# A change to a kernel

A Trainium2 kernel in Tile. Each change is traced through the code before it is run; then its result is given, and at the end why.

## The reference

~~~python
import math
import jax, jax.numpy as jnp
from jax import lax
import numpy as np
D_MODEL = 1024
BATCH = 1
SEQ = 512
DEPTH = 2
DEC_BATCH = 8
DEC_SEQ = 4
PAST_LEN = 4096
PAGE_SIZE = 128
N_RET_HEADS = 4
HD_QK = 128
HD_V = 256
D_RET_QK = N_RET_HEADS * HD_QK
D_RET_V = N_RET_HEADS * HD_V
D_CONV = 1024
CONV_W = 3
D_FF = 2816
CHUNK = 128
ROPE_BASE = 10000.0
NORM_EPS = 1e-6
N_NORMS = 6
IN_SIZES = (D_RET_QK, D_RET_QK, D_RET_V, D_RET_V, D_CONV, D_CONV, D_CONV, 2 * D_MODEL)
N_IN = sum(IN_SIZES)
kernel_name = "retention_shortconv_gated_hybrid_step"
def rmsnorm(x, g):
    xf = x.astype(jnp.float32)
    y = xf * lax.rsqrt(jnp.mean(xf * xf, axis=-1, keepdims=True) + NORM_EPS)
    return (y * g.astype(jnp.float32)).astype(x.dtype)
def head_rmsnorm(x):
    xf = x.astype(jnp.float32)
    return (xf * lax.rsqrt(jnp.mean(xf * xf, axis=-1, keepdims=True) + NORM_EPS)).astype(x.dtype)
def swiglu(x, w_up, w_down):
    gate, up = jnp.split(x @ w_up, 2, axis=-1)
    return (jax.nn.silu(gate) * up) @ w_down
def rotary(x, pos):
    d = x.shape[-1]
    half = d // 2
    inv_freq = ROPE_BASE ** (-(jnp.arange(half, dtype=jnp.float32) * 2.0 / d))
    ang = pos.astype(jnp.float32)[:, None] * inv_freq[None, :]
    cos = jnp.cos(ang)[None, :, None, :]
    sin = jnp.sin(ang)[None, :, None, :]
    xf = x.astype(jnp.float32)
    x1, x2 = xf[..., :half], xf[..., half:]
    return jnp.concatenate([x1 * cos - x2 * sin, x2 * cos + x1 * sin], axis=-1).astype(x.dtype)
def log_gammas():
    gam = 1.0 - jnp.exp(jnp.linspace(math.log(1.0 / 32), math.log(1.0 / 512), N_RET_HEADS, dtype=jnp.float32))
    return jnp.log(gam)
def retention(q, k, v, s0):
    B, T, H, _ = q.shape
    C = math.gcd(T, CHUNK)
    n = T // C
    lg = log_gammas()
    idx = jnp.arange(C, dtype=jnp.float32)
    diff = idx[:, None] - idx[None, :]
    dmat = jnp.where(diff[None] >= 0, jnp.exp(jnp.maximum(diff, 0.0)[None] * lg[:, None, None]), 0.0)
    xi = jnp.exp((idx[:, None] + 1.0) * lg[None, :])[None, :, :, None]
    zeta = jnp.exp((C - 1.0 - idx)[:, None] * lg[None, :])[None, :, :, None]
    g_chunk = jnp.exp(C * lg)[None, :, None, None]
    def to_chunks(t):
        return t.astype(jnp.float32).reshape(B, n, C, H, t.shape[-1]).transpose(1, 0, 2, 3, 4)
    def step(s, blk):
        qc, kc, vc = blk
        scores = jnp.einsum('bihd,bjhd->bhij', qc, kc) * dmat[None]
        inner = jnp.einsum('bhij,bjhe->bihe', scores, vc)
        cross = jnp.einsum('bihd,bhde->bihe', qc, s) * xi
        s_new = g_chunk * s + jnp.einsum('bjhd,bjhe->bhde', kc * zeta, vc)
        return s_new, inner + cross
    s_fin, o = lax.scan(step, s0.astype(jnp.float32), (to_chunks(q), to_chunks(k), to_chunks(v)))
    o = o.transpose(1, 0, 2, 3, 4).reshape(B, T, H, HD_V)
    return o.astype(v.dtype), s_fin.astype(s0.dtype)
def short_conv(a, buf, w):
    T = a.shape[1]
    full = jnp.concatenate([buf.astype(a.dtype), a], axis=1)
    z = sum(w[i] * full[:, i:i + T] for i in range(CONV_W))
    return z, full[:, -(CONV_W - 1):]
def mixer(u, pos, s0, buf0, w_in, conv_w, w_ret_out, w_conv_out, w_o):
    B, T, _ = u.shape
    proj = u @ w_in
    cuts = [int(c) for c in np.cumsum(IN_SIZES)[:-1]]
    q, k, v, g, bg, cg, xc, gates = jnp.split(proj, cuts, axis=-1)
    q = rotary(q.reshape(B, T, N_RET_HEADS, HD_QK), pos)
    k = rotary(k.reshape(B, T, N_RET_HEADS, HD_QK), pos) * (HD_QK ** -0.5)
    v = v.reshape(B, T, N_RET_HEADS, HD_V)
    o, s_new = retention(q, k, v, s0)
    o = head_rmsnorm(o).reshape(B, T, D_RET_V)
    o_ret = (jax.nn.silu(g) * o) @ w_ret_out
    z, buf_new = short_conv(cg * xc, buf0, conv_w)
    o_conv = (bg * z) @ w_conv_out
    gate_r, gate_c = jnp.split(jax.nn.sigmoid(gates), 2, axis=-1)
    merged = gate_r * o_ret + gate_c * o_conv
    return merged @ w_o, s_new, buf_new
def layer(x, pos, s0, buf0, norms, w_ffn1_up, w_ffn1_down, w_in, conv_w, w_ret_out, w_conv_out, w_o,
          w_ffn2_up, w_ffn2_down):
    h = x + 0.5 * rmsnorm(swiglu(rmsnorm(x, norms[0]), w_ffn1_up, w_ffn1_down), norms[1])
    m, s_new, buf_new = mixer(rmsnorm(h, norms[2]), pos, s0, buf0, w_in, conv_w, w_ret_out, w_conv_out, w_o)
    h = h + rmsnorm(m, norms[3])
    h = h + 0.5 * rmsnorm(swiglu(rmsnorm(h, norms[4]), w_ffn2_up, w_ffn2_down), norms[5])
    return h, s_new, buf_new
def setup_inputs(seed: int = 0) -> dict:
    key = jax.random.key(seed)
    ks = jax.random.split(key, 16)
    f32 = jnp.float32
    def nrm(k, shape, scale):
        return jax.random.normal(k, shape, f32) * scale
    return {
        "x_prompt": nrm(ks[0], (BATCH, SEQ, D_MODEL), 1.0),
        "x_sample": nrm(ks[1], (DEC_BATCH, DEC_SEQ, D_MODEL), 1.0),
        "state_ret": nrm(ks[2], (DEPTH, DEC_BATCH, N_RET_HEADS, HD_QK, HD_V), 1.0),
        "state_conv": nrm(ks[3], (DEPTH, DEC_BATCH, CONV_W - 1, D_CONV), 0.5),
        "norms": 1.0 + nrm(ks[4], (DEPTH, N_NORMS, D_MODEL), 0.05),
        "w_ffn1_up": nrm(ks[5], (DEPTH, D_MODEL, 2 * D_FF), D_MODEL ** -0.5),
        "w_ffn1_down": nrm(ks[6], (DEPTH, D_FF, D_MODEL), D_FF ** -0.5),
        "w_in": nrm(ks[7], (DEPTH, D_MODEL, N_IN), D_MODEL ** -0.5),
        "conv_w": nrm(ks[8], (DEPTH, CONV_W, D_CONV), CONV_W ** -0.5),
        "w_ret_out": nrm(ks[9], (DEPTH, D_RET_V, D_MODEL), D_RET_V ** -0.5),
        "w_conv_out": nrm(ks[10], (DEPTH, D_CONV, D_MODEL), D_CONV ** -0.5),
        "w_o": nrm(ks[11], (DEPTH, D_MODEL, D_MODEL), D_MODEL ** -0.5),
        "w_ffn2_up": nrm(ks[12], (DEPTH, D_MODEL, 2 * D_FF), D_MODEL ** -0.5),
        "w_ffn2_down": nrm(ks[13], (DEPTH, D_FF, D_MODEL), D_FF ** -0.5),
    }
def reference(x_prompt, x_sample, state_ret, state_conv, norms, w_ffn1_up, w_ffn1_down, w_in, conv_w,
              w_ret_out, w_conv_out, w_o, w_ffn2_up, w_ffn2_down):
    pos_p = jnp.arange(SEQ, dtype=jnp.int32)
    pos_s = PAST_LEN + jnp.arange(DEC_SEQ, dtype=jnp.int32)
    yp, ys = x_prompt, x_sample
    sp_list, bp_list, ss_list, bs_list = [], [], [], []
    for l in range(DEPTH):
        params = (norms[l], w_ffn1_up[l], w_ffn1_down[l], w_in[l], conv_w[l], w_ret_out[l], w_conv_out[l],
                  w_o[l], w_ffn2_up[l], w_ffn2_down[l])
        s0_p = jnp.zeros((BATCH, N_RET_HEADS, HD_QK, HD_V), x_prompt.dtype)
        b0_p = jnp.zeros((BATCH, CONV_W - 1, D_CONV), x_prompt.dtype)
        yp, sp, bp = layer(yp, pos_p, s0_p, b0_p, *params)
        ys, ss, bs = layer(ys, pos_s, state_ret[l], state_conv[l], *params)
        sp_list.append(sp); bp_list.append(bp); ss_list.append(ss); bs_list.append(bs)
    ret_state_prompt = jnp.stack(sp_list)
    conv_state_prompt = jnp.stack(bp_list)
    ret_state_sample = jnp.stack(ss_list)
    conv_state_sample = jnp.stack(bs_list)
    return (yp, ys, ret_state_prompt, conv_state_prompt, ret_state_sample, conv_state_sample)
_drawn_inputs = setup_inputs
def setup_inputs(seed=0):
    import zlib
    import numpy as np
    out = dict(_drawn_inputs(seed))
    spreads = {}
    factors = {}
    for name, (base, spread) in spreads.items():
        noise = np.random.default_rng([zlib.crc32(name.encode()), seed]).standard_normal(out[name].shape)
        drawn = base * np.exp(spread * noise) if base else spread * noise
        out[name] = __import__('jax').numpy.asarray(drawn.astype(out[name].dtype))
    for name, factor in factors.items():
        out[name] = (out[name] * factor).astype(out[name].dtype)
    return out
~~~

## The kernel

This version passes the check below. Parts that the changes do not touch are left out, as marked.

~~~python
import math
from contextlib import ExitStack
import numpy as np
import concourse.bass as bass
import concourse.tile as tile
from concourse import mybir
F32 = mybir.dt.float32
F32R = mybir.dt.float32r
AF = mybir.ActivationFunctionType
ALU = mybir.AluOpType
DM = 1024
SEQ = 512
# ... lines 13 to 16 left out
NT = SEQ + NS
HALF = NT // 2
# ... lines 19 to 21 left out
DV = 256
DFF = 2816
P = 128
KT = DM // P
FT = DFF // P
PARTS = [(0, 8), (8, 15), (15, 22)]
EPS = 1e-6
QK_SCALE = DQK ** -0.5
C_COS, C_SIN, C_XI, C_DM = 0, 544, 1088, 1600
C_ID, C_SEL = 2112, 2240
C_ZETA, C_ZS, C_MS, C_MB, C_NEG = 2368, 2372, 2388, 2516, 2524
C_END = 2528
I_Q, I_K, I_V, I_G, I_BG, I_CG, I_XC, I_GR, I_GC = 0, 4, 8, 16, 24, 32, 40, 48, 56
RAW_BUFS = 3
HL_BUFS = 6
LOOK = 4
U_BUFS = 47
T_BUFS = 12
TAIL = 5
# ... lines 41 to 49 stand in the diff
    gam = np.float32(1.0) - np.exp(lin.astype(np.float64)).astype(np.float32)
    return np.log(gam.astype(np.float64)).astype(np.float32)
def f32exp(x):
    return np.exp(x.astype(np.float32).astype(np.float64)).astype(np.float32)
def constant_table():
    c = np.zeros((P, C_END), np.float32)
    half = DQK // 2
    inv = np.power(np.float32(10000.0), -(np.arange(half, dtype=np.float32) * np.float32(2.0) / np.float32(DQK)))
    pos = np.concatenate([np.arange(SEQ), np.tile(PAST + np.arange(TS), NB)]).astype(np.float32)
    ang = (pos[:, None] * inv[None, :].astype(np.float32)).astype(np.float32).astype(np.float64)
    cos, sin = np.cos(ang).astype(np.float32).T, np.sin(ang).astype(np.float32).T
    c[:half, C_COS:C_COS + NT] = cos
    c[half:, C_COS:C_COS + NT] = cos
    c[:half, C_SIN:C_SIN + NT] = sin
    c[half:, C_SIN:C_SIN + NT] = -sin
    lg = log_gammas()
# ... lines 66 to 84 left out
class Job:
    def __init__(self, w, mv, evac, before=None, after=None):
        self.w, self.mv, self.evac, self.before, self.after = w, mv, evac, before, after
class Trunk:
    def __init__(self, ctx, tc, a):
# ... lines 90 to 93 left out
        self.wp = ctx.enter_context(tc.tile_pool(name="wts", bufs=1))
        self.pp = ctx.enter_context(tc.tile_pool(name="psum", bufs=1, space=bass.MemoryType.PSUM))
        self.uid = 0
        self.jobs = []
        self.n_loaded = self.n_prepped = 0
        self.raw, self.hl = {}, {}
# ... lines 100 to 106 left out
    def t(self, s, dt=F32):
        return self.tp.tile([P, HALF], dt, tag="t", name=self.name(s))
    def ps(self):
        return self.pp.tile([P, 512], F32, tag="mm", bufs=4, name=self.name("mm"))
    def misc(self):
        return self.pp.tile([P, 512], F32, tag="misc", bufs=4, name=self.name("misc"))
    def c(self, at, n, rows=P):
        return self.const[:rows, at:at + n]
    def hs(self, half):
        return slice(half * HALF, (half + 1) * HALF)
    def load(self, upto):
        while self.n_loaded < min(upto, len(self.jobs)):
            w = self.jobs[self.n_loaded].w
            n = w.shape[1]
            r = self.wp.tile([P, 1024], F32, tag="raw", bufs=RAW_BUFS, name=self.name("raw"))
            self.nc.sync.dma_start(out=r[:, :n], in_=w)
            self.raw[self.n_loaded] = (r, n)
            self.n_loaded += 1
    def prep_hi(self):
        i = self.n_prepped
        self.load(i + 1)
        r, n = self.raw.pop(i)
        hi = self.wp.tile([P, 1024], F32R, tag="whi", bufs=HL_BUFS, name=self.name("whi"))
        lo = self.wp.tile([P, 1024], F32R, tag="wlo", bufs=HL_BUFS, name=self.name("wlo"))
        self.nc.scalar.activation(out=hi[:, :n], in_=r[:, :n], func=AF.Copy)
        self.hl[i] = (hi, lo)
        self.n_prepped += 1
        def prep_lo(eng):
            eng.tensor_tensor(out=lo[:, :n], in0=r[:, :n], in1=hi[:, :n].bitcast(F32), op=ALU.subtract)
            self.load(i + 1 + RAW_BUFS)
        return prep_lo
    def prep(self, upto):
        while self.n_prepped < min(upto, len(self.jobs)):
            self.prep_hi()(self.nc.vector)
    def mm(self, ps, w, x, start, stop):
        self.nc.tensor.matmul(out=ps[:, :HALF], lhsT=w, rhs=x, start=start, stop=stop)
    def step(self, i, k, nk, mv, banks):
        hi, lo = self.hl[i]
        ks = slice(k * P, (k + 1) * P)
        xh, xl = mv
        for half, ps in banks:
            self.mm(ps, hi[:, ks], xh[:, self.hs(half)], k == 0, False)
            self.mm(ps, hi[:, ks], xl[:, self.hs(half)], False, False)
        for half, ps in banks:
            self.mm(ps, lo[:, ks], xh[:, self.hs(half)], False, k == nk - 1)
        self.clock += 3 * len(banks) * 0.1157
    def run(self, i):
        j = self.jobs[i]
        self.prep(i + 1 + LOOK)
        if j.before:
            j.before()
        mv = j.mv()
        banks = [(0, self.ps()), (1, self.ps())]
        for k, m in enumerate(mv):
            self.step(i, k, len(mv), m, banks)
            self.tick()
        for half, ps in banks:
            self.evac(j, half, ps)
        if j.after:
            j.after()
    def evac(self, j, half, ps):
        rest = j.evac(half, ps)
        if rest:
            rest()
    def tick(self, drain=False):
        while self.side and (drain or self.clock - self.side_at >= self.side[0][0]):
            self.side.pop(0)[1]()
    def square_sum(self, acc, half, src, f, later=None):
        nc = self.nc
        if f == 0:
            nc.scalar.activation(out=acc[:, self.hs(half)], in_=src, func=AF.Square)
# ... lines 178 to 180 left out
        a = acc[:, self.hs(half)]
        if f < KT - 1:
            nc.gpsimd.tensor_tensor(out=a, in0=a, in1=q, op=ALU.add)
            return
        def last():
            nc.vector.scalar_tensor_tensor(out=a, in0=q, scalar=EPS * DM / P, in1=a, op0=ALU.add, op1=ALU.add)
        if later is None:
            last()
        else:
            later.append(last)
    def urgent(self):
        return self.tc.high_priority(offset=URGENT)
    def rstd(self, acc, half, out, d):
        nc = self.nc
        ps = self.misc()
        nc.tensor.matmul(out=ps[:, :HALF], lhsT=self.ones, rhs=acc[:, self.hs(half)], start=True, stop=True)
        self.clock += 0.457
        y, q = self.t("y0"), self.t("yq")
        with self.urgent():
            nc.scalar.activation(out=y, in_=ps[:, :HALF], func=AF.Abs_reciprocal_sqrt, scale=1.0 / d)
            nc.scalar.activation(out=q, in_=y, func=AF.Square)
            nc.vector.scalar_tensor_tensor(out=q, in0=ps[:, :HALF], scalar=-0.5 / d, in1=q, op0=ALU.mult, op1=ALU.mult)
            nc.vector.scalar_tensor_tensor(out=out[:, self.hs(half)], in0=q, scalar=1.5, in1=y, op0=ALU.add, op1=ALU.mult)
    def split(self, hi, lo, x, sl):
        self.nc.scalar.activation(out=hi[:, sl], in_=x[:, sl], func=AF.Copy)
        self.nc.vector.tensor_tensor(out=lo[:, sl], in0=x[:, sl], in1=hi[:, sl].bitcast(F32), op=ALU.subtract)
    def gain(self, l, n, f):
        return self.par[:, (l * 6 + n) * KT + f:(l * 6 + n) * KT + f + 1]
    def ffn_jobs(self, ph):
# ... lines 210 to 212 left out
        jobs = []
        ph["y"] = {}
        for pi, (p0, p1) in enumerate(PARTS):
            hh = {}
            def pair(i, hh=hh):
                st = {}
                def mv():
                    return list(zip(ph["xh"], ph["xl"]))
                def ev_gate(half, ps):
                    g = st[half] = self.t("sg")
                    nc.vector.tensor_tensor(out=g, in0=ps[:, :HALF], in1=ph["r"][:, self.hs(half)], op=ALU.mult)
                    return lambda: nc.scalar.activation(out=g, in_=g, func=AF.Silu)
                def ev_up(half, ps):
                    if half == 0:
                        hh[i] = (self.u("hh", F32R), self.u("hl", F32R))
                    s = self.hs(half)
                    t = self.t("tu")
                    nc.vector.tensor_tensor(out=t, in0=ps[:, :HALF], in1=ph["r"][:, s], op=ALU.mult)
                    hi, lo = hh[i]
                    def rest():
                        nc.vector.tensor_tensor(out=t, in0=t, in1=st[half], op=ALU.mult)
                        nc.scalar.activation(out=hi[:, s], in_=t, func=AF.Copy)
                        nc.vector.tensor_tensor(out=lo[:, s], in0=t, in1=hi[:, s].bitcast(F32), op=ALU.subtract)
                    return rest
                return [Job(up[l, n, i], mv, ev_gate), Job(up[l, n, FT + i], mv, ev_up)]
            for i in range(p0, p1):
                jobs += pair(i)
            def dn(m, pi=pi, p0=p0, p1=p1, hh=hh):
                last = pi == len(PARTS) - 1
                def mv():
                    return [hh[i] for i in range(p0, p1)]
                def ev(half, ps):
                    s = self.hs(half)
                    if pi == 0:
                        if half == 0:
                            ph["y"][m] = self.u("y")
                        nc.scalar.activation(out=ph["y"][m][:, s], in_=ps[:, :HALF], func=AF.Copy)
                    else:
                        y = ph["y"][m][:, s]
                        nc.vector.tensor_tensor(out=y, in0=ps[:, :HALF], in1=y, op=ALU.add)
                        if last:
                            self.y_stats(ph, m, half)
                return Job(down[l, n, m, :, p0 * P:p1 * P], mv, ev)
            jobs += [dn(m) for m in range(KT)]
        return jobs
    def y_stats(self, ph, m, half):
        if m == 0 and half == 0:
            ph["yacc"] = self.u("yacc")
        later = ph.setdefault("last", []) if half else None
        self.square_sum(ph["yacc"], half, ph["y"][m][:, self.hs(half)], m, later)
    def mix_jobs(self, ph):
# ... lines 264 to 266 left out
        jobs = []
# ... lines 268 to 270 left out
        def mv():
            return list(zip(ph["xh"], ph["xl"]))
        def rot(half, ps, dst, s):
# ... lines 274 to 277 left out
            nc.vector.scalar_tensor_tensor(out=d, in0=ps[:, :HALF], scalar=s, in1=cr[:, sl], op0=ALU.mult, op1=ALU.mult)
            for o, i in ((slice(64, 128), slice(0, 64)), (slice(0, 64), slice(64, 128))):
                nc.vector.scalar_tensor_tensor(out=t[o, :], in0=ps[i, :HALF], scalar=s, in1=sr[i, sl],
                                               op0=ALU.mult, op1=ALU.mult)
            nc.vector.tensor_tensor(out=d, in0=d, in1=t, op=ALU.add)
        def head(h):
# ... lines 284 to 292 left out
            def ev_v(e):
                def ev(half, ps):
                    if half == 0:
                        st["v"][e] = self.u("v")
                    s = self.hs(half)
                    nc.vector.tensor_tensor(out=st["v"][e][:, s], in0=ps[:, :HALF], in1=ph["r"][:, s], op=ALU.mult)
                return ev
            def ev_g(e):
                def ev(half, ps):
                    if half == 0:
                        st["sg"][e] = self.u("sg")
                    s = self.hs(half)
                    g = st["sg"][e][:, s]
                    nc.vector.tensor_tensor(out=g, in0=ps[:, :HALF], in1=ph["r"][:, s], op=ALU.mult)
                    nc.scalar.activation(out=g, in_=g, func=AF.Silu)
                return ev
# ... lines 309 to 311 left out
            return [Job(w[l, I_Q + h], mv, ev_q), Job(w[l, I_K + h], mv, ev_k),
                    Job(w[l, I_V + 2 * h], mv, ev_v(0)), Job(w[l, I_V + 2 * h + 1], mv, ev_v(1)),
                    Job(w[l, I_G + 2 * h], mv, ev_g(0)), Job(w[l, I_G + 2 * h + 1], mv, ev_g(1), after=go)]
        def conv(f):
            st = {}
            def ev_cg(half, ps):
                t = st[half] = self.t("cg")
                nc.vector.tensor_tensor(out=t, in0=ps[:, :HALF], in1=ph["r2"][:, self.hs(half)], op=ALU.mult)
            def ev_xc(half, ps):
                if half == 0:
                    A = st["A"] = self.u("A")
                    S = st["S"] = self.tp.tile([P, NB, 6], F32, tag="as", bufs=2, name=self.name("as"))
                    nc.gpsimd.memset(A[:, 0:2], 0.0)
                    nc.gpsimd.tensor_copy(S[:, :, 0:2], ph["sc"][:, f])
                A, S = st["A"], st["S"]
                t = st[half]
                n = HALF if half == 0 else SEQ - HALF
                nc.vector.tensor_tensor(out=A[:, 2 + half * HALF:2 + half * HALF + n], in0=ps[:, :n], in1=t[:, :n],
                                        op=ALU.mult)
                if half == 1:
                    nc.vector.tensor_tensor(out=S[:, :, 2:6], in0=ps[:, n:HALF].rearrange("p (b j) -> p b j", j=TS),
                                            in1=t[:, n:HALF].rearrange("p (b j) -> p b j", j=TS), op=ALU.mult)
                    z = st["z"] = self.u("z")
                    zs = z[:, SEQ:NT].rearrange("p (b j) -> p b j", j=TS)
                    cw = [self.cw[:, (l * 3 + i) * KT + f:(l * 3 + i) * KT + f + 1] for i in range(3)]
                    nc.scalar.activation(out=z[:, :SEQ], in_=A[:, 0:SEQ], func=AF.Copy, scale=cw[0])
                    nc.scalar.activation(out=zs, in_=S[:, :, 0:4], func=AF.Copy, scale=cw[0])
                    for i in (1, 2):
                        nc.vector.scalar_tensor_tensor(out=z[:, :SEQ], in0=A[:, i:i + SEQ], scalar=cw[i],
# ... lines 341 to 343 left out
                    nc.gpsimd.tensor_copy(ph["cs"][:, f, 0:2], A[:, SEQ:SEQ + 2])
                    nc.gpsimd.tensor_copy(ph["cs"][:, f, 2:18].rearrange("p (b j) -> p b j", j=2), S[:, :, 4:6])
            def ev_bg(half, ps):
                s = self.hs(half)
                t = self.t("bg")
                nc.vector.tensor_tensor(out=t, in0=ps[:, :HALF], in1=ph["r"][:, s], op=ALU.mult)
# ... lines 350 to 354 left out
            return [Job(w[l, I_CG + f], mv, ev_cg), Job(w[l, I_XC + f], mv, ev_xc), Job(w[l, I_BG + f], mv, ev_bg)]
        def split_bz(f):
            bzhl[f] = (self.u("bh", F32R), self.u("bl", F32R))
            self.split(*bzhl[f], bz.pop(f), slice(0, NT))
        def split_ret(f):
            rhl[f] = (self.u("rh", F32R), self.u("rl", F32R))
            self.split(*rhl[f], ret.pop(f), slice(0, NT))
        def out_pair(m, wi, wo, hl, last):
            st = {}
            def ev_gate(half, ps):
# ... lines 365 to 368 left out
                nc.vector.tensor_tensor(out=g, in0=ps[:, :HALF], in1=ph["r"][:, s], op=ALU.mult)
                nc.scalar.activation(out=g, in_=g, func=AF.Sigmoid)
            def ev_out(half, ps):
                s = self.hs(half)
                g = st["g"][:, s]
                nc.vector.tensor_tensor(out=g, in0=ps[:, :HALF], in1=g, op=ALU.mult)
                if not last:
                    rm[m] = st["g"]
                    return
                if half == 0 and (m < 3 or m == KT - 1):
# ... lines 379 to 384 left out
            return [Job(w[l, wi + m], mv, ev_gate), Job(wo[l, m], lambda: [hl[f] for f in range(KT)], ev_out)]
# ... lines 386 to 388 left out
        def ready_ret():
            self.tick(drain=True)
            for f in range(KT):
# ... lines 392 to 395 left out
        def ready_merged():
            for m in range(3, KT - 1):
                mhl[m] = (self.u("mh", F32R), self.u("ml", F32R))
                self.split(*mhl[m], rm.pop(m), slice(0, NT))
        def wo(m):
            def ev(half, ps):
                if half == 0:
                    ph["y"][m] = self.u("y")
                nc.scalar.activation(out=ph["y"][m][:, self.hs(half)], in_=ps[:, :HALF], func=AF.Copy)
                self.y_stats(ph, m, half)
            return Job(a["w_o"][l, m], lambda: [mhl[f] for f in range(KT)], ev)
        def out_states():
            nc.gpsimd.dma_start(out=a["conv_out"][l], in_=ph["cs"])
        for h in range(NH):
            jobs += head(h)
        first = len(jobs)
        for f in range(3):
            jobs += conv(f)
        jobs[first].before = square_r
        first = len(jobs)
        for m in range(KT):
            jobs += out_pair(m, I_GR, a["w_ret_out"], rhl, False)
        jobs[first].before = ready_ret
        first = len(jobs)
        for f in range(3, KT):
            jobs += conv(f)
        jobs[first].before = ready_conv
        jobs[-1].after = out_states
        for m in range(KT):
            jobs += out_pair(m, I_GC, a["w_conv_out"], bzhl, True)
        jobs[-1].before = ready_merged
        jobs += [wo(m) for m in range(KT)]
        return jobs
    def mix_start(self, ph):
        nc, l = self.nc, ph["l"]
        ph["cosr"], ph["sinr"] = self.u("cosr"), self.u("sinr")
        ph["sc"] = self.tp.tile([P, KT, NB, 2], F32, tag="sc", bufs=1, name=self.name("sc"))
        ph["cs"] = self.tp.tile([P, KT, 18], F32, tag="cs", bufs=1, name=self.name("cs"))
        nc.gpsimd.dma_start(out=ph["sc"], in_=self.a["state_conv"][l])
    def mix_tables(self, ph, half):
        nc, s = self.nc, self.hs(half)
        r = ph["r"][:, s]
        nc.vector.tensor_tensor(out=ph["cosr"][:, s], in0=r, in1=self.c(C_COS, NT)[:, s], op=ALU.mult)
        nc.vector.tensor_tensor(out=ph["sinr"][:, s], in0=r, in1=self.c(C_SIN, NT)[:, s], op=ALU.mult)
    def retention(self, ph, st):
# ... lines 441 to 446 left out
        S = slice(SEQ, NT)
# ... lines 448 to 450 left out
        def every_b(at):
            return self.c(at, TS).unsqueeze(1).to_broadcast([P, NB, TS])
# ... lines 453 to 458 left out
        nc.vector.tensor_tensor(out=k4[:, :, 1], in0=kb, in1=k4[:, :, 0].bitcast(F32), op=ALU.subtract)
        for e in range(2):
# ... lines 461 to 463 left out
            nc.vector.tensor_tensor(out=v4[:, 1], in0=vb, in1=v4[:, 0].bitcast(F32), op=ALU.subtract)
# ... lines 465 to 470 left out
        nc.vector.tensor_tensor(out=qm[:, :, NS:NS + TS], in0=bj(qx), in1=qm[:, :, 0:TS].bitcast(F32), op=ALU.subtract)
# ... lines 472 to 474 left out
        def split_state(g):
            hi, lo = d["hl", g] = self.u("s0h", F32R, [P, 2, DV]), self.u("s0l", F32R, [P, 2, DV])
            nc.scalar.activation(out=hi, in_=d["s0", g], func=AF.Copy)
            nc.vector.tensor_tensor(out=lo, in0=d["s0", g], in1=hi.bitcast(F32), op=ALU.subtract)
        load_state(0)
        load_state(1)
        def s_transposes():
            ps = self.misc()
# ... lines 483 to 487 left out
            nc.scalar.activation(out=d["v4"][:, 0:DV], in_=ps[:, P:3 * P], func=AF.Copy)
            nc.scalar.activation(out=d["kps"][:, 0:P], in_=ps[:, 0:P], func=AF.Copy)
# ... lines 490 to 494 left out
        def s_scores():
            ps = self.misc()
# ... lines 497 to 506 left out
        def s_group(g):
            px, py = self.misc(), self.misc()
            hi, lo = d.pop(("hl", g))
            n = 0
            for b in range(2):
                lhsT = self.qm[:, (2 * g + b) * P:(2 * g + b + 1) * P]
                for x in (hi, lo):
# ... lines 514 to 522 left out
            if g == 0:
                nc.scalar.activation(out=oc, in_=px[:64, :DV], func=AF.Copy)
            else:
                nc.vector.tensor_tensor(out=oc, in0=px[:64, :DV], in1=oc, op=ALU.add)
            s0 = d.pop(("s0", g))
# ... lines 528 to 536 left out
        def p_tk():
            ps = self.misc()
# ... lines 539 to 542 left out
            nc.scalar.activation(out=d["kn"][:, :SEQ], in_=ps, func=AF.Copy, scale=self.c(C_ZETA + h, 1))
        def p_tv(i):
            ps = self.misc()
            for c in range(2):
                for e in range(2):
                    at = (2 * i + c) * P
                    nc.tensor.transpose(ps[:, (2 * c + e) * P:(2 * c + e + 1) * P], v[e][:, at:at + P], ident)
            self.clock += 0.44
            d["vn", i] = self.u("vn")
            nc.scalar.activation(out=d["vn", i][:, :SEQ], in_=ps, func=AF.Copy)
        def p_scores():
            ps = self.misc()
            for c in range(4):
                cs = slice(c * P, (c + 1) * P)
# ... lines 557 to 566 left out
        def vn(c, e0, e1):
            at = (c % 2) * DV
            return d["vn", c // 2][:, at + e0:at + e1]
        def state(c):
            return d["S", (c - 1) // 2][:, ((c - 1) % 2) * DV:((c - 1) % 2 + 1) * DV]
        def p_states(i):
            ps = self.misc()
# ... lines 574 to 587 left out
        def p_out(e):
            ps = self.misc()
            for c in range(4):
                cs = slice(c * P, (c + 1) * P)
# ... lines 592 to 598 left out
            nc.scalar.activation(out=d["o", e][:, :SEQ], in_=ps, func=AF.Copy)
        def s_out():
            ps = self.misc()
# ... lines 602 to 605 left out
            d["acc"] = self.u("hacc")
            q1 = self.u("hsq")
            for e in range(2):
                nc.scalar.activation(out=d["o", e][:, S], in_=ps[:, e * P:e * P + NS], func=AF.Copy)
            nc.scalar.activation(out=d["acc"], in_=d["o", 0], func=AF.Square)
            nc.scalar.activation(out=q1, in_=d["o", 1], func=AF.Square)
            nc.vector.scalar_tensor_tensor(out=d["acc"], in0=q1, scalar=EPS * DV / P, in1=d["acc"],
                                           op0=ALU.add, op1=ALU.add)
            for e in range(2):
                nc.gpsimd.tensor_tensor(out=sg[e], in0=d["o", e], in1=sg[e], op=ALU.mult)
        def h_norm():
            rh = self.u("rh")
            for half in range(2):
                self.rstd(d["acc"], half, rh, DV)
            for e in range(2):
                nc.vector.tensor_tensor(out=sg[e], in0=sg[e], in1=rh, op=ALU.mult)
                ph["ret"][2 * h + e] = sg[e]
            d.clear()
        self.side_at = self.clock
        self.side += [(1.5, s_transposes), (3.0, p_tk), (4.5, s_scores), (6.0, lambda: p_tv(0)), (7.5, lambda: s_group(0)),
                      (9.0, lambda: p_tv(1)), (11.5, lambda: s_group(1)), (13.0, p_scores), (15.5, lambda: s_group(2)),
                      (17.0, lambda: p_states(0)), (19.5, lambda: s_group(3)), (21.0, lambda: p_states(1)),
                      (24.0, lambda: p_out(0)), (26.5, lambda: p_out(1)), (29.0, s_out), (34.0, h_norm)]
    def run_part(self, i, half, mid=None, at=0, ps=None):
        mv = self.jobs[i].mv()
        ps = self.ps() if ps is None else ps
        for k, m in enumerate(mv):
            self.step(i, k, len(mv), m, [(half, ps)])
            if mid and k == at:
                mid()
        return ps
    def gpost(self, ph, f):
        at = (ph["l"] * 3 + ph["pre"] // 2) * KT + f
        return self.gp[:, at:at + 1]
    def pre_tiles(self, nxt):
        nxt["acc"], nxt["r"] = self.u("acc"), self.u("r")
        nxt["xh"] = [self.u("xh", F32R) for _ in range(KT)]
        nxt["xl"] = [self.u("xl", F32R) for _ in range(KT)]
    def pre_hi(self, nxt, f, half):
        s = self.hs(half)
        self.nc.scalar.activation(out=nxt["xh"][f][:, s], in_=self.x[:, f, s], func=AF.Copy,
                                  scale=self.gain(nxt["l"], nxt["pre"], f))
    def pre_lo(self, nxt, f, half):
        s = self.hs(half)
        self.nc.vector.scalar_tensor_tensor(
            out=nxt["xl"][f][:, s], in0=self.x[:, f, s], scalar=self.gain(nxt["l"], nxt["pre"], f),
            in1=nxt["xh"][f][:, s].bitcast(F32), op0=ALU.mult, op1=ALU.subtract)
    def pre_sum(self, nxt, f, half):
        self.square_sum(nxt["acc"], half, self.x[:, f, self.hs(half)], f)
    def chain(self, ev, at, ph, nxt, half):
        nc, s = self.nc, self.hs(half)
        ts = {}
        def scale(f):
            t = ts[f] = self.t("yg")
            nc.vector.scalar_tensor_tensor(out=t, in0=ph["y"][f][:, s], scalar=self.gpost(ph, f), in1=ph["ry"][:, s],
                                           op0=ALU.mult, op1=ALU.mult)
        def add(f):
            x = self.x[:, f, s]
            nc.vector.tensor_tensor(out=x, in0=x, in1=ts.pop(f), op=ALU.add)
            if nxt is None:
                nc.sync.dma_start(out=self.a["y"][f, :, s], in_=x)
        for f in range(KT):
            t = at + STEP * f
            ev(t, lambda f=f: scale(f))
            ev(t + STEP + 0.4, lambda f=f: add(f))
# ... lines 671 to 677 stand in the diff
        def step(k):
            for n in range(3):
                self.step(i0 + n, k, KT, (nxt["xh"][k], nxt["xl"][k]), [(half, banks[n])])
        def part(n):
            banks.append(self.run_part(i0 + n, half, ps=self.misc() if n == 4 else None))
        for k in range(KT):
            ev(at + k * d / KT * 3, lambda k=k: step(k))
        for n in range(3, HEAD):
            ev(at + n * d, lambda n=n: part(n))
        return banks
    def boundary(self, ph, nxt, i):
        nc, script = self.nc, []
        def ev(t, fn):
# ... lines 691 to 720 stand in the diff
            self.head_rest(nxt, i + TAIL)
    def play(self, script):
        E = mybir.EngineType
        with self.tc.manual_schedule(engines={E.DVE, E.Activation, E.Pool}):
            for _, _, fn in sorted(script, key=lambda e: e[:2]):
                fn()
    def later_prep(self, ev, hi, lo, eng):
        d = []
        ev(hi, lambda: d.append(self.prep_hi()))
        ev(lo, lambda: d[0](eng))
    def head_script(self, ev, nxt, i0):
        nc = self.nc
# ... lines 733 to 763 stand in the diff
        hl = self.hl
        for n in range(3):
            hl[n] = (self.wp.tile([P, 1024], F32R, tag="whi", bufs=HL_BUFS, name=self.name("whi")),
# ... lines 767 to 801 stand in the diff
        nc.sync.dma_start(out=self.cw, in_=a["conv_w"])
        for l in range(DEPTH):
            for n, s in ((0, 0.5), (1, 1.0), (2, 0.5)):
                src = self.par[:, (l * 6 + 2 * n + 1) * KT:(l * 6 + 2 * n + 2) * KT]
                nc.vector.tensor_scalar(out=self.gp[:, (l * 3 + n) * KT:(l * 3 + n + 1) * KT], in0=src, scalar1=s,
                                        scalar2=None, op0=ALU.mult)
    def trunk(self):
        nc, a = self.nc, self.a
        lg = log_gammas()
        self.g_chunk = f32exp(np.float32(P) * lg)
        self.g_sample = f32exp(np.float32(TS) * lg)
        self.const = self.cp.tile([P, C_END], F32, tag="ct", name="ct")
        self.par = self.cp.tile([P, DEPTH * 6 * KT], F32, tag="par", name="par")
        self.cw = self.cp.tile([P, DEPTH * 3 * KT], F32, tag="cw", name="cw")
        self.gp = self.cp.tile([P, DEPTH * 3 * KT], F32, tag="gp", name="gp")
        self.qm = self.cp.tile([P, NB * (P + TS)], F32R, tag="qm", name="qm")
        self.l1 = self.cp.tile([P, P], F32R, tag="l1", name="l1")
        self.x = self.cp.tile([P, KT, NT], F32, tag="x", name="x")
# ... lines 820 to 824 left out
        for l in range(DEPTH):
            phases += [dict(kind="ffn", l=l, n=0, pre=0), dict(kind="mix", l=l, pre=2), dict(kind="ffn", l=l, n=1, pre=4)]
        for ph in phases:
            starts.append(len(self.jobs))
            self.jobs += self.mix_jobs(ph) if ph["kind"] == "mix" else self.ffn_jobs(ph)
        starts.append(len(self.jobs))
        self.begin(phases[0])
        for n, ph in enumerate(phases):
            i1 = starts[n + 1]
            for i in range(starts[n] + HEAD, i1 - TAIL):
                self.run(i)
            self.boundary(ph, phases[n + 1] if n + 1 < len(phases) else None, i1 - TAIL)
# ... lines 837 to 846 left out
def kernel(**inputs):
# ... lines 848 to 850 left out
    x = np.concatenate([i["x_prompt"].reshape(SEQ, DM), i["x_sample"].reshape(NS, DM)], 0)
    arrays = {
        "x": np.ascontiguousarray(x.T).reshape(KT, P, NT),
        "state_ret": np.ascontiguousarray(i["state_ret"]),
        "state_conv": np.ascontiguousarray(
            i["state_conv"].reshape(DEPTH, NB, 2, KT, P).transpose(0, 4, 3, 1, 2)),
        "norms": np.ascontiguousarray(i["norms"].reshape(DEPTH * 6 * KT, P).T),
        "conv_w": np.ascontiguousarray(i["conv_w"].reshape(DEPTH * 3 * KT, P).T),
# ... lines 859 to 866 left out
    outs = {
        "y": (KT, P, NT),
        "ret_p": (DEPTH, NH, DQK, DV),
        "ret_s": (DEPTH, NB, NH, DQK, DV),
        "conv_out": (DEPTH, P, KT, 18),
    }
    nc = bacc.Bacc("TRN2", target_bir_lowering=False, num_devices=1)
    dram = {n: nc.dram_tensor("in_" + n, v.shape, F32, kind="ExternalInput").ap() for n, v in arrays.items()}
    for n, s in outs.items():
        dram[n] = nc.dram_tensor("out_" + n, s, F32, kind="ExternalOutput").ap()
# ... lines 877 to 879 left out
    y = np.ascontiguousarray(got["y"].reshape(DM, NT).T)
    cs = got["conv_out"].transpose(0, 3, 2, 1).reshape(DEPTH, 18, DM)
    return (
        y[:SEQ].reshape(1, SEQ, DM),
        y[SEQ:].reshape(NB, TS, DM),
        got["ret_p"].reshape(DEPTH, 1, NH, DQK, DV),
        np.ascontiguousarray(cs[:, :2]).reshape(DEPTH, 1, 2, DM),
        got["ret_s"],
        np.ascontiguousarray(cs[:, 2:]).reshape(DEPTH, NB, 2, DM),
    )
~~~

## The check

Each version is built for the chip and then run in the instruction-level simulator with its race detector on. The run must end, and the outputs must be finite and agree with the reference within bounds. A version can fail by a data race, a semaphore race, a deadlock, NaN or inf, wrong values, a read of memory that it has not written, or a refusal by the build. The simulator fills memory that was never written with NaN and refuses most reads of bytes that still belong to an earlier tile. Tile gives a tile its slot at its first write; tiles of one tag take their slots in the order in which the code first writes them, while other ready work may be reordered; a deadlock over slots is found when the kernel is built. The race detector takes semaphore waits and drains, with what follows from them, as order. Queue order serves between TensorE's matmuls and transposes, except in the row-tile case below; on another engine it does not order a compute instruction's write after an earlier compute instruction's read, whatever the distance. It also counts as data races, when nothing orders them, two engines on one PSUM bank and 32-partition quadrant, reads included; two matmuls from different row tiles of one tiling mode into one bank and quadrant; and two Pool instructions in which different Q7 cores both read or both write the same 16 partitions, the cores being counted from each operand's start partition. A wait on an engine's compute instruction covers its earlier compute instructions. Most reads of SBUF or PSUM bytes last written under another tensor's name are refused, padding included.

## Change 1, to the kernel above

~~~diff
--- before.py
+++ after.py
@@ -41,9 +41,11 @@
 HEAD = 5
 MM = 0.1157
 STEP = 1.2
-CHAIN_A = 3.8
-ONES_B = 1.7
+CHAIN_A = 3.2
+LAST_B = 1.2
+ONES_B = 2.2
 CHAIN_B = 3.9
+SUM_LAG = 3.0
 URGENT = 300
 def log_gammas():
     lin = np.linspace(math.log(1.0 / 32), math.log(1.0 / 512), NH, dtype=np.float32)
@@ -671,7 +673,7 @@
             if nxt is not None:
                 ev(t + STEP + 0.8, lambda f=f: self.pre_hi(nxt, f, half))
                 ev(t + 2 * STEP + 0.8, lambda f=f: self.pre_lo(nxt, f, half))
-                ev(t + STEP + 1.2, lambda f=f: self.pre_sum(nxt, f, half))
+                ev(t + STEP + SUM_LAG, lambda f=f: self.pre_sum(nxt, f, half))
     def head_part(self, ev, at, nxt, i0, half):
         banks = [self.ps() for _ in range(3)]
         d = KT * 3 * MM
@@ -691,30 +693,30 @@
             script.append((t, len(script), fn))
         mvs = [self.jobs[i + n].mv() for n in range(TAIL)]
         d = len(mvs[0]) * 3 * MM
+        tb = -d * TAIL
         banks = {}
         self.prep(i + HL_BUFS)
         self.tc.keep_in_program_order(nc.scalar.preload_act_table(AF.Abs_reciprocal_sqrt))
         ph["ry"] = self.u("ry")
         def part(n, half):
-            banks[n, half] = self.run_part(i + n, half)
+            mid = (lambda: self.rstd(ph["yacc"], 0, ph["ry"], DM)) if half == 1 and n == 0 else None
+            banks[n, half] = self.run_part(i + n, half, mid, 4)
         for half in range(2):
             at = -d * TAIL * (2 - half)
             for n in range(TAIL):
                 ev(at + d * n, lambda n=n, half=half: part(n, half))
                 ev(at + d * (n + 1) + 0.1, lambda n=n, half=half: self.evac(self.jobs[i + n], half, banks[n, half]))
-        tb = -d * TAIL
-        ev(tb + 0.5, lambda: self.rstd(ph["yacc"], 0, ph["ry"], DM))
         if nxt is not None:
             self.pre_tiles(nxt)
         self.chain(ev, tb + CHAIN_A, ph, nxt, 0)
-        ev(1.0, lambda: ph["last"].pop()())
+        ev(LAST_B, lambda: ph["last"].pop()())
         ev(ONES_B, lambda: self.rstd(ph["yacc"], 1, ph["ry"], DM))
         self.chain(ev, CHAIN_B, ph, nxt, 1)
         if nxt is not None:
+            V, G = nc.vector, nc.gpsimd
             self.head_script(ev, nxt, i + TAIL)
-            for n, (hi, lo, eng) in enumerate(((tb + d + 0.9, tb + d + 1.9, nc.gpsimd),
-                                               (tb + 2 * d + 0.9, tb + 2 * d + 1.9, nc.gpsimd),
-                                               (tb + 3 * d + 2, 3.0, nc.vector), (tb + 4 * d + 2, 7.0, nc.vector))):
+            for hi, lo, eng in ((tb + d + 0.9, tb + d + 1.9, G), (tb + 2 * d + 0.9, tb + 2 * d + 1.9, G),
+                                (tb + 3 * d + 2, 3.0, V), (tb + 4 * d + 2, 7.0, V), (6.0, 7.0, G), (20.0, 21.0, G)):
                 self.later_prep(ev, hi, lo, eng)
         self.play(script)
         if nxt is not None:
@@ -733,31 +735,32 @@
         d = KT * 3 * MM
         if nxt["kind"] == "mix":
             self.mix_start(nxt)
-        nxt["b0"] = self.head_part(ev, 0.0, nxt, i0, 0)
-        nxt["out"] = []
-        def copy(n):
-            t = self.t("out")
-            nc.scalar.activation(out=t, in_=nxt["b0"][n][:, :HALF], func=AF.Copy)
-            nxt["out"].append(t)
-        for n in range(3):
-            ev(3 * d + 0.1 + 0.3 * n, lambda n=n: copy(n))
+        banks, out = [], [{}, {}]
+        banks.append(self.head_part(ev, 0.0, nxt, i0, 0))
+        def copy(n, half):
+            t = out[half][n] = self.t("out")
+            nc.scalar.activation(out=t, in_=banks[half][n][:, :HALF], func=AF.Copy)
+        def rest(half):
+            if nxt["kind"] == "mix":
+                self.mix_tables(nxt, half)
+            for n in range(HEAD):
+                self.evac(self.jobs[i0 + n], half, out[half].get(n, banks[half][n]))
         ev(3 * d + 0.5, lambda: self.rstd(nxt["acc"], 0, nxt["r"], DM))
-        nxt["b1"] = self.head_part(ev, HEAD * d, nxt, i0, 1)
-        ev(HEAD * d + 3 * d + 0.5, lambda: self.rstd(nxt["acc"], 1, nxt["r"], DM))
-        def first_half():
-            if nxt["kind"] == "mix":
-                self.mix_tables(nxt, 0)
-            for n in range(HEAD):
-                self.evac(self.jobs[i0 + n], 0, nxt["out"][n] if n < 3 else nxt["b0"][n])
-        ev(HEAD * d + 2.5, first_half)
+        banks.append(self.head_part(ev, HEAD * d, nxt, i0, 1))
+        ev((HEAD + 3) * d + 0.5, lambda: self.rstd(nxt["acc"], 1, nxt["r"], DM))
+        for half in range(2):
+            for n in range(3):
+                ev((HEAD * half + 3) * d + 0.1 + 0.3 * n, lambda n=n, half=half: copy(n, half))
+        ev(HEAD * d + 2.5, lambda: rest(0))
+        nxt["rest"] = lambda: rest(1)
     def head_rest(self, nxt, i0):
-        self.prep(i0 + HEAD + 2)
-        if nxt["kind"] == "mix":
-            self.mix_tables(nxt, 1)
-        for n in range(HEAD):
-            self.evac(self.jobs[i0 + n], 1, nxt["b1"][n])
+        nxt["rest"]()
     def begin(self, ph):
         nc, a = self.nc, self.a
+        script = []
+        def ev(t, fn):
+            script.append((t, len(script), fn))
+        nc.scalar.preload_act_table(AF.Abs_reciprocal_sqrt)
         nc.sync.dma_start(out=self.par, in_=a["norms"])
         xin = a["x"].rearrange("f p t -> p f t")
         raw = [self.wp.tile([P, 1024], F32, tag="raw", bufs=RAW_BUFS, name=self.name("raw")) for _ in range(3)]
@@ -767,35 +770,56 @@
                      self.wp.tile([P, 1024], F32R, tag="wlo", bufs=HL_BUFS, name=self.name("wlo")))
         self.pre_tiles(ph)
         A, B = self.hs(0), self.hs(1)
-        for g in range(2):
-            fs, ks = slice(4 * g, 4 * g + 4), slice(512 * g, 512 * g + 512)
-            nc.sync.dma_start(out=self.x[:, fs, A], in_=xin[:, fs, A])
-            for n in range(3):
-                nc.sync.dma_start(out=raw[n][:, ks], in_=self.jobs[n].w[:, ks])
-        for g in range(2):
-            fs = slice(4 * g, 4 * g + 4)
-            nc.sync.dma_start(out=self.x[:, fs, B], in_=xin[:, fs, B])
+        def load_x(f0, f1, s):
+            nc.sync.dma_start(out=self.x[:, f0:f1, s], in_=xin[:, f0:f1, s])
+        def load_w(n, g):
+            nc.sync.dma_start(out=raw[n][:, 512 * g:512 * g + 512], in_=self.jobs[n].w[:, 512 * g:512 * g + 512])
+        load_x(0, 2, A)
+        for n in range(3):
+            load_w(n, 0)
+        load_x(2, 4, A)
+        load_x(4, 8, A)
+        for n in range(3):
+            load_w(n, 1)
+        load_x(0, 4, B)
         self.n_loaded = self.n_prepped = 3
-        for g in range(2):
+        def w_hi(n, g):
             ks = slice(512 * g, 512 * g + 512)
+            nc.scalar.activation(out=hl[n][0][:, ks], in_=raw[n][:, ks], func=AF.Copy)
+        def w_lo(n, g):
+            ks = slice(512 * g, 512 * g + 512)
+            nc.vector.tensor_tensor(out=hl[n][1][:, ks], in0=raw[n][:, ks], in1=hl[n][0][:, ks].bitcast(F32),
+                                    op=ALU.subtract)
+        def x(f, half):
+            self.pre_hi(ph, f, half)
+            self.pre_lo(ph, f, half)
+        def w(n, g):
+            w_hi(n, g)
+            w_lo(n, g)
+        t = -9.0
+        for fn in (lambda: x(0, 0), lambda: w(0, 0), lambda: w(1, 0), lambda: w(2, 0), lambda: x(1, 0), lambda: x(2, 0),
+                   lambda: x(3, 0), lambda: x(4, 0), lambda: w(0, 1), lambda: w(1, 1), lambda: w(2, 1),
+                   lambda: x(5, 0), lambda: x(6, 0), lambda: x(7, 0)):
+            ev(t, fn)
+            t += 0.1
+        def more():
+            self.load(5)
+            load_x(4, 8, B)
+            self.load(6)
             for n in range(4):
-                self.pre_hi(ph, 4 * g + n, 0)
-                self.pre_lo(ph, 4 * g + n, 0)
-                if n < 3:
-                    hi, lo = hl[n]
-                    nc.scalar.activation(out=hi[:, ks], in_=raw[n][:, ks], func=AF.Copy)
-                    nc.vector.tensor_tensor(out=lo[:, ks], in0=raw[n][:, ks], in1=hi[:, ks].bitcast(F32), op=ALU.subtract)
-        self.load(6)
-        for f in range(KT):
-            self.pre_sum(ph, f, 0)
-        for f in range(KT):
-            self.pre_hi(ph, f, 1)
-            self.pre_lo(ph, f, 1)
-        self.prep(5)
-        for f in range(KT):
-            self.pre_sum(ph, f, 1)
-        script = []
-        self.head_script(lambda t, fn: script.append((t, len(script), fn)), ph, 0)
+                x(n, 1)
+            for f in range(KT):
+                self.pre_sum(ph, f, 0)
+            self.prep(5)
+            for n in range(4, 8):
+                x(n, 1)
+            for f in range(KT):
+                self.pre_sum(ph, f, 1)
+        ev(-1.0, more)
+        self.head_script(ev, ph, 0)
+        V, G = nc.vector, nc.gpsimd
+        for hi, lo, eng in ((18.0, 19.0, V), (20.0, 21.0, G)):
+            self.later_prep(ev, hi, lo, eng)
         self.play(script)
         self.head_rest(ph, 0)
         nc.sync.dma_start(out=self.const, in_=a["consts"])
~~~

### Trace

1. The diff, hunk by hunk.
   - Constants: `CHAIN_A` 3.2, `LAST_B` 1.2, `ONES_B` 2.2, `SUM_LAG` 3.0.
   - `chain`: `pre_sum` moves from `t + STEP + 1.2` to `t + STEP + SUM_LAG`. It touches `acc` and a "t" tile.
   - `boundary`: the script entry at `tb + 0.5` for `rstd` of half 0 is removed. The call becomes `mid` inside `run_part` of job `i`, half 1, at k = 4. It touches `yacc`, `ry`, a "misc" bank, and "t" tiles.
   - `boundary`: two more `later_prep` entries are added, at (6.0, 7.0) and (20.0, 21.0), on Pool. They touch tags "whi", "wlo" and "raw".
   - `head_script`/`head_rest`: half 1 also gets three "out" copies. `rest(half)` does the evacuations, and `prep(i0 + HEAD + 2)` is removed.
   - `begin`: DMA pieces are reordered, conversions become script entries from -9.0, `more` sits at -1.0, and two `later_prep` entries sit at 18.0 and 20.0.

2. `pre_sum`. With a mixer tail d = 8*3*0.1157 = 2.777 and `tb` = -13.88. For f = 7, half 0 runs at -13.88 + 3.2 + 8.4 + 4.2 = 1.92. With the 7-block FFN tail (15 to 22), d = 2.43, `tb` = -12.15, and the time is 3.65. The reader is `rstd(nxt["acc"], 0, ...)` at 3*2.777 + 0.5 = 8.83. Half 1, f = 7, runs at 3.9 + 8.4 + 4.2 = 16.5, with its reader at 22.7. The sums are written before their readers in script order.

3. Earlier `CHAIN_A`. `pre_lo` for half 0, f = 7 with the FFN tail falls at -12.15 + 3.2 + 8.4 + 3.2 = 2.65, and `step(7)` falls at 7*1.041 = 7.29. For f = 0 the times are -5.75 against 0. Half 1, f = 7 gives 15.5 against 21.17, and f = 3 gives 10.7 against 17.0. Every `xh`/`xl` is written before its matmul is traced.

4. New Pool preps. `self.prep(i + HL_BUFS)` prepares through i+5. The six later entries prepare i+6 to i+11. With six slots, i+10 takes the slot of i+4, whose last reader `part(4, 1)` is at -d, ahead of 6.0. Job i+11 takes the slot of i+5, the first head job.
   Could 20.0 deadlock, since `step(7)` of half 1 still reads i+5 at 21.17? ScalarE waits there for TensorE. Those matmuls need `xh[7]` and `xl[7]` (script times 14.3 and 15.5) and banks freed by the half-0 copies (8.43 to 9.03). None needs a ScalarE or Pool instruction placed after 20.0. The release depends on all accessors, later traced ones included, so the wait ends. `load(i + 1 + RAW_BUFS)` reuses the raw slot of the job just converted.

5. `begin`. `raw[n]` columns 0 to 511 and 512 to 1023 are loaded before `w(n, 0)` and `w(n, 1)`. Half A of x arrives as 0:2, 2:4 and 4:8. Half B features 0:4 arrive before `more`, and 4:8 arrive inside `more` before `x(4..7, 1)`. `load(5)` reuses raw slots whose readers are already traced at -9.0 to -7.7. `prep(5)` fills hi/lo tiles 3 and 4, the 18.0 entry fills 5, and 20.0 takes the slot of job 0, which is read until 21.17 as in step 4. `head_rest` then has jobs prepared through 6, and `run(5)` asks for 10, so 7, 8 and 9 follow after the head reads. Nothing is missing.

6. Copies and evacuations. `banks.append(self.head_part(...))` fills entry 0, then entry 1. The list of half 1 is complete after `part(4)` at 13.88 + 11.11 = 24.99, and `nxt["rest"]` runs after `play`. `out[half].get(n, banks[half][n])` evaluates the default too, but all five banks exist by 16.4 for half 0 (the last at 11.11). The half-1 copies at 22.3, 22.6 and 22.9 follow `step(7)` at 21.17. Mixer tables for half 1 follow `rstd` at 22.7. The "t" tiles held are three copies, a held gate, and short-lived chain and `rstd` tiles, which is under `T_BUFS = 12`.

7. The moved `rstd` of `yacc`, half 0. Who completes `yacc[:, 0:272]` before it is read? The five tail jobs are m = 3 to 7. Half 0 has `at = -2*TAIL*d`, and `ev(at + d * (n + 1) + 0.1, ...)` gives these evacuations:
   - n = 0 (m = 3): `tb` - 4d + 0.1.
   - n = 2 (m = 5): `tb` - 2d + 0.1.
   - n = 3 (m = 6): `tb` - d + 0.1.
   - n = 4 (m = 7): `tb` + 0.1.

   `part(0, 1)` is at exactly `tb`. `play` sorts by `e[:2]` and calls each `fn()` to its end, so `part(0, 1)` is traced whole before the evacuation at `tb` + 0.1.

8. Does `mid` run at once or later? `run_part` has `if mid and k == at: mid()`, a plain call during tracing after block 4. Inside it, `rstd` issues `matmul(... rhs=acc[:, self.hs(half)], start=True, stop=True)`. At that point `yacc` of half 0 holds the squares for m = 0 to 6. The call for m = 7 comes later: `evac` → `y_stats` → `square_sum`, and with `half` = 0 the `later` argument is None, so `last()` runs there. It adds the m = 7 square and `EPS * DM / P`. The removed entry at `tb + 0.5` stood after `tb` + 0.1, while the new call stands before it.

9. Does Tile restore the intended order? Dependencies follow the access history. The ones matmul is traced first, so it depends on the m = 6 writer, and the later `last()` becomes a write after that read. That is synchronised, hence no race. The memory is written and finite, so no unwritten read arises either. PSUM slots hold too: bank (4, 0) and bank (0, 1) are live with the other mm tiles evacuated, so the early `rstd` can finish and ScalarE goes on to the evacuation.

10. Effect. `ry` of half 0 is the reciprocal root of a sum over seven of eight feature blocks, still divided by 1024. With blocks of similar energy it is too large by about sqrt(8/7) = 1.069. `chain` multiplies all eight `y[f]` by it and adds the result to x. This happens at all six boundaries for tokens 0 to 271, and carries into `y` and into later states. Half 1 is intact: m = 7 is evacuated at 0.1, the deferred `last` runs at 1.2, and `rstd` at 2.2.

11. Weighing. The head slots, the begin order and the sums close in steps 2 to 6. The incomplete `yacc` is fixed by trace order on every schedule and gives a finite error of about 7 per cent in each normalised branch, which hi/lo split matmuls suggest is far outside the bounds. The forecast is wrong values.

Verdict before the run: it gives wrong values (chance of passing: 4 in 100).

### Result

The version gave wrong values.

~~~text
output 0 (1, 512, 1024): relative error 6.810e-02 (under 2e-2 is asked for); farthest at (0, 75, 84): -6.327826976776123 for -5.489048004150391
output 1 (8, 4, 1024): relative error 1.927e-05 (under 2e-2 is asked for); farthest at (1, 0, 734): 0.5474569201469421 for 0.547660231590271
output 2 (2, 1, 4, 128, 256): relative error 2.560e-02 (under 2e-2 is asked for); farthest at (1, 0, 3, 116, 38): -3.277283191680908 for -3.0467159748077393
output 3 (2, 1, 2, 1024): relative error 2.954e-03 (under 2e-2 is asked for); farthest at (1, 0, 1, 403): 2.4769744873046875 for 2.498115062713623
output 4 (2, 8, 4, 128, 256): relative error 6.164e-06 (under 2e-2 is asked for); farthest at (0, 0, 3, 66, 169): 0.2915910482406616 for 0.29183822870254517
output 5 (2, 8, 2, 1024): relative error 1.367e-05 (under 2e-2 is asked for); farthest at (1, 0, 0, 640): 0.4959370791912079 for 0.4960865080356598
~~~

## Trying a fix

Steps 7 and 8 found this fault: `mid` reads `yacc` before `evac` of job `i + 4`, half 0. Output 0's 6.810e-02 and output 2's 2.560e-02 fit step 10. The repair must trace that evacuation before `part(0, 1)`; this keeps the moved `rstd`.

~~~diff
--- before.py
+++ after.py
@@ -706,5 +706,6 @@
             for n in range(TAIL):
                 ev(at + d * n, lambda n=n, half=half: part(n, half))
-                ev(at + d * (n + 1) + 0.1, lambda n=n, half=half: self.evac(self.jobs[i + n], half, banks[n, half]))
+                lag = -0.1 if half == 0 and n == TAIL - 1 else 0.1
+                ev(at + d * (n + 1) + lag, lambda n=n, half=half: self.evac(self.jobs[i + n], half, banks[n, half]))
         if nxt is not None:
             self.pre_tiles(nxt)
~~~

The entry now stands at `tb` - 0.1, after `part(4, 0)` at `tb` - d and before `part(0, 1)` at `tb`, so the m = 7 square and the epsilon enter `yacc` before the ones matmul. That matmul gains a wait on earlier work only, with no cycle and no added tile. Evacuation order is unchanged. The remaining risk is a smaller value error in half 0 that the 7 per cent error hid; outputs 1 and 5 were already accurate. Chance of passing: 95 in 100.

The patched version passed the check.

The run confirms the cause: with that evacuation moved ahead of `part(0, 1)`, all outputs agree, though the patched version was not run on a chip. The patch cures the fault, because the ones-matmul now reads the complete `yacc`. It adds only the order that the sum needs and takes back no line of the change. The evacuation must come before the ones matmul, not necessarily before all of `part(0, 1)`: calling that `evac` inside `mid`, before `rstd`, in place of its own script entry, would serve too. Nothing here tests the later Pool preps or the new `begin` alone.

## Why change 1 failed

Tile builds a dependency from the order in which accesses are traced, so a reader traced before a writer is never made to wait for it. This comes from Tile's access tracking and from `play`, which runs each `fn()` whole. Before the change a separate script entry, sorted behind the last evacuation, protected the read. The emitted program itself reads the short sum, so a chip would give the same wrong values (not run).

The trace in hindsight. Steps 7 and 8 decided it: the host entry's time against the evacuation's, and `mid()` as a plain call.

Step 6 is false in "a held gate". With an FFN head, the fifth job is the gate of the third pair and its up job comes after the head, so two gates are held, one per half. The verdict is unaffected.

Step 10's "Half 1 is intact" holds for its own sum, not for all of its values. Prompt tokens from 272 on take in the error of earlier tokens through retention and the short convolution: output 3, the convolution state of prompt tokens 510 and 511, is off by 2.954e-03, against 1.367e-05 for the samples in output 5.

Step 11's "far outside the bounds" was a guess about a bound not yet printed; the message gives 2e-2, which outputs 0 and 2 break. The failing run reported no race or deadlock and the patched version passed, which settles the doubts of steps 4 and 9 for the simulator.

To carry over. When a timed script entry becomes a callback inside another entry, compare the host entry's sort time with that of the last writer of the data read. Tile orders accesses as traced, so a reader traced before its last writer gets, without a race, what the earlier writers left: here a finite, incomplete sum. With no earlier writer it would read unwritten memory.
